# A change to a kernel

A Trainium2 kernel in raw Bass. Each change is traced through the code before it is run; then its result is given, and at the end why.

## The inputs

From the reference program:

~~~python
D_MODEL = 1024
BATCH = 1
SEQ = 256
DEPTH = 1
MEM_LEN = 256
MLA_NOPE = 128
MLA_ROPE = 64
MLA_V = 128
MLA_HEADS = D_MODEL // MLA_V
MLA_KV_RANK = 256
GLA_HEADS = 4
GLA_DK = D_MODEL // 2 // GLA_HEADS
GLA_DV = D_MODEL // GLA_HEADS
GLA_GATE_RANK = 16
GLA_GATE_NORMALIZER = 16.0
GLA_CHUNK = 64
MEM_HEADS = 4
MEM_DQK = 64
MEM_DV = D_MODEL // MEM_HEADS
N_BRANCHES = 3
D_FF = 4 * D_MODEL
ATTN_BLOCK = 128
ROPE_THETA = 10000.0
EPS = 1e-6
IN_SPLITS = (
    MLA_HEADS * (MLA_NOPE + MLA_ROPE),
    MLA_KV_RANK,
    MLA_ROPE,
    GLA_HEADS * GLA_DK,
    GLA_HEADS * GLA_DK,
    GLA_HEADS * GLA_DV,
    GLA_GATE_RANK,
    GLA_HEADS * GLA_DV,
    MEM_HEADS * MEM_DQK,
    N_BRANCHES * D_MODEL,
)
D_IN = sum(IN_SPLITS)
GRID_W = 64
CTX_LEN = 256
HEAD_DIM = 64
A_HEADS = 8
A_KV_HEADS = 2
A_GROUPS = A_HEADS // A_KV_HEADS
B_HEADS = 8
B_KV_HEADS = 2
B_GROUPS = B_HEADS // B_KV_HEADS
WINDOW = 128
BLOCK = 128
D_FF_2 = 2816
CONV_WIDTH = 3
LN_EPS = 1e-5
N_MOD = 6
def setup_inputs(seed=0):
    out = dict(first_inputs(seed))
    for name, value in second_inputs(seed + 1).items():
        if name != "x":
            out[name + "_2"] = value
    return out
def setup_inputs(seed=0):
    import zlib
    import numpy as np
    out = dict(_drawn_inputs(seed))
    spreads = {}
    factors = {'g_mix': 4.041,
     'b_gate': 8.0,
     'g_ckv': 8.0,
     'g_q_nope': 8.0,
     'g_k_nope': 8.0,
     'g_q_rope': 8.0,
     'g_k_rope': 8.0,
     'b_gla_gate': 8.0,
     'g_gla_out': 8.0,
     'g_mem': 8.0,
     'g_q_mem': 8.0,
     'g_k_mem': 8.0,
     'g_ffn': 3.334,
     'ctx_2': 8.0,
     'c_ctx_2': 6.141,
     'b_mod_2': 5.738,
     'b_in_2': 8.0,
     'attn_sink_2': 8.0,
     'q_norm_g_2': 8.0,
     'k_norm_g_2': 8.0,
     'w_branch_b_2': 2.958,
     'ln1_b_2': 2.876,
     'conv_b_2': 8.0,
     'ln2_b_2': 2.85}
    for name, (base, spread) in spreads.items():
        noise = np.random.default_rng([zlib.crc32(name.encode()), seed]).standard_normal(out[name].shape)
        drawn = base * np.exp(spread * noise) if base else spread * noise
        out[name] = jnp.asarray(drawn.astype(out[name].dtype))
    for name, factor in factors.items():
        out[name] = (out[name] * factor).astype(out[name].dtype)
    return out
~~~

## The kernel

This version passes the check below. Parts that the changes do not touch are left out, as marked.

~~~python
from contextlib import ExitStack
import numpy as np
import concourse.bass as bass
import concourse.mybir as mybir
F32 = mybir.dt.float32
F32R = mybir.dt.float32r
I32 = mybir.dt.int32
I8 = mybir.dt.int8
ALU = mybir.AluOpType
ACT = mybir.ActivationFunctionType
AX = mybir.AxisListType
P = 128
D = 1024
SEQ = 256
T = SEQ // P
KT = D // P
NEG = -1e30
EPS = 1e-6
H_MLA, NOPE, ROPE, V_MLA, KV_RANK = 8, 128, 64, 128, 256
# ... lines 20 to 36 left out
COLS = 512
AHEAD = 3
class Order:
    def __init__(self, eng, sem):
        self.eng, self.sem, self.n, self.i, self.per = eng, sem, 0, None, 0
    def done(self, ins):
        self.n += 1
        ins.then_inc(self.sem, 1)
        self.eng.wait_ge(self.sem, self.n if self.i is None else self.n + self.per * self.i)
    def enter(self, i, per):
        self.i, self.per, self.n0 = i, per, self.n
    def leave(self, times):
        assert self.n - self.n0 == self.per, (self.n - self.n0, self.per)
        self.n += self.per * (times - 1)
        self.i = None
def panels():
    out = [(f"MK{c}", KT, 1) for c in range(3)]
    out += [("AQ", KT, 2)]
    out += [(n, KT, 1) for n in ("CK", "GQ", "GK", "V0", "V1", "R0", "R1", "Q0", "Q1", "Q2", "G20", "G21")]
    out += [(f"UKV{c}", KV_RANK // P, 1) for c in range(4)]
    out += [(f"G{b}{c}", KT, 1) for b in (1, 0) for c in range(2)]
    out += [("WO0", KT, 1), ("WO1", KT, 1), ("CX", KT, 2)]
    out += [(f"WU{c}", KT, 1) for c in range(D_FF // COLS)]
    out += [("WD0", D_FF // P, 1), ("WD1", D_FF // P, 1)]
    out += [(f"IN{c}", KT, 1) for c in range(7)]
    out += [("BA0", KT // 2, 1), ("BA1", KT // 2, 1), ("BB0", KT // 2, 1), ("BB1", KT // 2, 1)]
    out += [("OUT0", KT, 1), ("OUT1", KT, 1)]
    out += [(f"UP{c}", KT, 2) for c in range(FF2 // (COLS // 2))]
# ... lines 65 to 67 left out
class Plan:
    def __init__(self):
        self.no, self.unit, self.landed, self.cols = {}, {}, [], []
        loads = [0] * RING
        for i, (name, kts, per_unit) in enumerate(panels()):
            self.no[name], self.unit[name] = i, len(self.landed)
            for u in range(len(self.landed), len(self.landed) + kts // UNIT):
                loads[u % RING] += 16 * per_unit
                self.landed.append(loads[u % RING])
                self.cols.append(NARROW.get(name, COLS))
        self.units = len(self.landed)
    def bank(self, name):
        return self.no[name] % 2, self.no[name] // 2
PLAN = Plan()
def uses(names, banks=2):
    return {n: (i % banks, i // banks) for i, n in enumerate(names)}
AB_KEYS, AB_QUERIES, AB_OUT = 12, 13, 18
AB_GATE = 2
MOD_CTX = 4
MOD_LOOP = 3
MOD_UNIT = 3
MOD_DOWN = (2, 8, 17, 21, 26)
MOD_TURN = (9, 14, 22, 27)
AB_STEPS = 2 * HEADS * T
AB_FILL = ["IN4", "IN5", "IN6", "BA0", "BA1"]
AB_LAST = 2
def ab_units(i):
    n, steps = (3 * KT + 2 * KT // 2) // UNIT - AB_LAST, AB_STEPS - 1
# ... lines 96 to 99 left out
def t_names():
# ... lines 101 to 112 left out
    out += g("oab", 4)[2:] + g("ym", 4) + g("gate2", 2) + g("x3", 4)
# ... lines 114 to 121 left out
            out.append(f"{name}.O{i - 1}")
        out += extra.get(i, [])
    return out
T_USE = uses(t_names())
S_USE = uses([f"MEM.{i}" for i in range(H_MEM)] + ["gla.0.0", "gla.0.1", "gla.off"]
             + [f"gla.{s}.{t}" for s in range(1, 8) for t in range(T)]
             + [f"MLA.{i}" for i in range(H_MLA)] + [f"AB.{i}" for i in range(2 * HEADS * T)])
LT_ORDER = ["me", "h", "y", "hc", "h2", "x2", "oab", "ym", "x3"]
class Room:
    LINE, END = 64, 229344
    def __init__(self, at):
        assert at % self.LINE == 0, at
        self.at = at
    def take(self, size):
        self.at += -(-size // self.LINE) * self.LINE
        assert self.at <= self.END, self.at
    def here(self, line=LINE):
        return Room(-(-self.at // line) * line)
def hybrid_kernel(nc, a, out):
    ctx = ExitStack()
    with ctx:
        def sem(name):
            return ctx.enter_context(nc.semaphore(name))
        def sb(name, shape, dt=F32, room=None):
            room = base if room is None else room
            v = nc.alloc_sbuf_tensor_at(name, shape, dt, offset=room.at)
            room.take(int(np.prod(shape[1:])) * (1 if dt is I8 else 4))
            return v
        base = Room(16512)
        acc = [ctx.enter_context(nc.psum_tensor(f"acc{i}", [P, T, COLS], F32)) for i in range(2)]
        tb = [ctx.enter_context(nc.psum_tensor(f"turned{i}", [P, COLS], F32)) for i in range(2)]
        sc = [ctx.enter_context(nc.psum_tensor(f"scores{i}", [P, COLS], F32)) for i in range(2)]
        raw = sb("raw", [P, RING, UNIT, COLS])
        whi = sb("whi", [P, RING, UNIT, COLS], F32R)
        wlo = sb("wlo", [P, RING, UNIT, COLS], F32R)
        x = sb("x_res", [P, T, D])
        lta = [sb(f"lta_{n}", [P, KT, SEQ], F32R) for n in ("hi", "lo")]
        ident = sb("ident", [P, P])
# ... lines 160 to 165 left out
        ln1c = sb("ln1c", [P, 16])
        x3c = sb("x3c", [P, 16])
        one_col = sb("one_col", [P, 1])
        sic = sb("sic", [P, 16])
        rot = sb("rot", [P, 2, T, 64])
        bias = sb("bias", [P, 2, COLS])
        wm = sb("wm", [P, KT // UNIT, UNIT, COLS])
        modrow = sb("modrow", [2, COLS])
        turn = sb("turn", [P, 2, COLS])
        prob = sb("prob", [P, 2, COLS])
        probT = sb("probT", [P, 2, COLS])
        work = sb("work", [P, T, D])
        stat = sb("stat", [P, 8, 16])
        soft = sb("soft", [P, 4, 10])
        gains = sb("gains", [P, 6 * 64 + DV_GLA + HEADS])
        ROWS, at = {}, 0
        for name, n in (("g_mem", 8), ("g_mix", 8), ("g_ffn", 8), ("g_ckv", 2), ("c_2", 8), ("c_ctx_2", 8),
                        ("g_q_nope", 1), ("g_k_nope", 1), ("b_gla_gate", 4), ("b_mod_2", 48)):
            ROWS[name] = (at, n)
            at += n
        assert at == 96
        def col(name, k=0, n=1):
            return vcol[:, ROWS[name][0] + k:ROWS[name][0] + k + n]
        GAIN, at = {}, 0
        for name, n in (("g_q_rope", 64), ("g_k_rope", 64), ("g_q_mem", 64), ("g_k_mem", 64), ("q_norm_g_2", 64),
                        ("k_norm_g_2", 64), ("g_gla_out", DV_GLA), ("attn_sink_2", HEADS)):
            GAIN[name] = gains[:, at:at + n]
            at += n
        shared = base.here(COLS)
        one = shared.here()
        arena = sb("arena", [P, 20736], F32, one)
        ckT = [sb(f"ckT_{n}", [P, 2, SEQ], F32R, one) for n in ("hi", "lo")]
        gmask = sb("gmask", [P, 7, P], I8, one)
        def ar(at, *shape):
            v = arena[:, at:at + int(np.prod(shape))]
            if len(shape) == 1:
                return v
            names = "abcd"[:len(shape)]
            return v.rearrange(f"p ({' '.join(names)}) -> p {' '.join(names)}", **dict(zip(names, shape)))
        o_mem = ar(0, T, D)
        r_gla = ar(2048, T, D)
        o_mla = ar(4096, T, D)
        gqT, gkT = ar(4096, H_GLA, SEQ), ar(5120, H_GLA, SEQ)
        mqT, mkT = ar(4096, 2, SEQ), ar(4608, 2, SEQ)
        decay = ar(6144, H_GLA, SEQ)
# ... lines 211 to 216 left out
        memx = ar(11264, T, D)
        attn = ar(11264, 3, H_GLA, P)
        og = ar(6144, T, H_GLA, DV_GLA)
        zb, ze = ar(11264, H_GLA, SEQ), ar(12288, H_GLA, SEQ)
        zflag = ar(13312, H_GLA * T, P)
        wg, aT = ar(14336, 512), ar(14848, SEQ)
        ck = ar(15360, T, 320)
        aq = ar(16000, T, 272)
        gv = ar(16544, T, D)
        gq, gk = ar(18592, T, 512), ar(19616, T, 512)
        gqd, gkd = ar(18592, H_GLA, SEQ), ar(19616, H_GLA, SEQ)
        qnT, knT = ar(15360, H_MLA, SEQ), ar(17408, H_MLA, SEQ)
        qrT, kpT = ar(19456, H_MLA // 2, SEQ), ar(20480, SEQ)
        kpe = work[:, 0, 512:768].rearrange("p (t c) -> p t c", t=T)
        room = ar(4096, T * H_MLA, NOPE)
        qh = ar(8192, T * H_MLA, NOPE + ROPE)
        kh = ar(11264, T * H_MLA, NOPE + V_MLA)[:, :, 0:NOPE]
        og_heads = ar(6144, T * H_GLA, DV_GLA)
        og_sq = probT[:].rearrange("p a b -> p (a b)").rearrange("p (h c) -> p h c", c=DV_GLA)
        vrow = [ar(4096 + 128 * i, 128) for i in range(3)]
        ltb = [sb(f"ltb_{n}", [P, KT, SEQ], F32R, shared) for n in ("hi", "lo")]
        last = shared.here()
        kvx = sb("kvx", [P, T, COLS], F32, shared)
        two = shared.here(COLS)
        msum = [work[:].rearrange("p t (j c) -> p (t j) c", c=COLS), turn]
        ff = [sb(f"ff_{n}", [P, D_FF // P, SEQ], F32R, two) for n in ("hi", "lo")]
        up = [prob, probT]
        later = shared.here(COLS)
        diag = sb("diag", [P, KT, P], F32, later)
        ones = sb("ones", [P, P], F32, later)
        gate_row = sb("gate_row", [P, D], F32, later)
        three = later.here()
        qkv = sb("qkv", [P, T, 1536], F32, three)
        qT = [sb(f"qT_{b}", [P, HEADS // 2, SEQ], F32, three) for b in "ab"]
        kT = [sb(f"kT_{b}", [P, KVH, 2 * SEQ], F32, three) for b in "ab"]
        kdup = sb("kdup", [P, 2, T, KVH * 2 * HD], F32, three)
        gate2 = sb("gate2", [P, T, 2 * D], F32, three)
        oab = sb("oab", [P, T, D], F32, three)
        ym = work
        four = later.here()
        lnrow = sb("lnrow", [P, 2, D], F32, four)
        four.take(Room.LINE)
        actT = [sb(f"act_{n}", [P, FT2, SEQ], F32R, four) for n in ("hi", "lo")]
        upv = [prob, probT]
        conv = [sb("conv", [P, 4, SEQ], F32, four)[:], work[:, 0].rearrange("p (j s) -> p j s", j=4)]
        sig = sb("sig", [P, 2, SEQ], F32, last)
        tap = sb("tap", [P, 4, 4], F32, last)
        landed = [sem(f"weights_landed{i}") for i in range(RING)]
        hi_ready, split_ready, unit_used = sem("hi_ready"), sem("split_ready"), sem("unit_used")
        panel_out = [sem(f"panel_out{i}") for i in range(2)]
        t_full = [sem(f"turned_full{i}") for i in range(2)]
        t_free = [sem(f"turned_free{i}") for i in range(2)]
        s_full = [sem(f"scores_full{i}") for i in range(2)]
        s_free = [sem(f"scores_free{i}") for i in range(2)]
        lt_hi, lt_ready = sem("stationary_hi"), sem("stationary_ready")
        soft_ready = sem("maxima_ready")
        mod_landed = [sem(f"mod_landed{i}") for i in range(KT // UNIT)]
# ... lines 274 to 287 left out
        def rope(eng, done, y1, y2, x1, x2, cos, sin, tmp):
# ... lines 289 to 293 left out
            done(eng.tensor_tensor(y2, y2, tmp, ALU.add))
        def heads(v, n):
            return v.rearrange("p (h c) -> p h c", h=n)
        def rope_2d(eng, done, dst, src, n, t, room):
# ... lines 298 to 301 left out
            rope(eng, done, quarter(dst, 0), quarter(dst, 1), quarter(src, 0), quarter(src, 1), *ang,
                 room[:, 0:32 * n].rearrange("p (h f c) -> p h f c", f=2, c=16))
# ... lines 304 to 315 left out
        def normed(t):
            room = oab[:, t, 512:1024]
# ... lines 318 to 357 left out
        def _(sp):
            for t in range(T):
                sp.dma_start(memx[:, t], a["mem"][t * P:(t + 1) * P, :]).then_inc(ev(f"mem{t}_landed"), 16)
            def bias_load(name):
                n = n_gate[name]
                sp.wait_ge(bias_used, n + 1)
# ... lines 364 to 371 left out
                sp.dma_start(bias[:, n % 2], src.partition_broadcast(P)).then_inc(bias_landed[n % 2], 16)
            def panel(name):
                for k in range(units_of(name)):
# ... lines 375 to 377 left out
                    sp.wait_ge(split_ready, u + 1)
# ... lines 379 to 387 left out
            for name in PLAN.no:
                if name.startswith("WU"):
                    if name == "WU0":
                        u0 = PLAN.unit[name]
                        with sp.Fori(0, D_FF // COLS) as c:
                            for k in range(KT // UNIT):
                                sp.wait_ge(split_ready, u0 + k + 1 + 4 * c)
                                sp.dma_start(raw[:, (u0 + k) % RING],
                                             rows(a["w_up"], k)[:, :, bass.ds(COLS * c, COLS)])\
                                  .then_inc(landed[(u0 + k) % RING], 16)
                elif name.startswith("UP"):
                    if name == "UP0":
                        u0 = PLAN.unit[name]
                        with sp.Fori(0, FF2 // 256) as c:
                            for k in range(KT // UNIT):
                                sp.wait_ge(split_ready, u0 + k + 1 + 4 * c)
                                for e in range(2):
                                    sp.dma_start(raw[:, (u0 + k) % RING, :, 256 * e:256 * e + 256],
# ... lines 406 to 409 left out
                if name == "MK0":
                    sp.dma_start(x[:], a["x"].rearrange("(t p) d -> p t d", p=P)).then_inc(ev("x_landed"), 16)
                    for row, (first, n) in list(ROWS.items())[1:]:
                        sp.dma_start(vrow[0][first:first + n, :], a[row].rearrange("(r c) -> r c", c=P))\
                          .then_inc(ev("rows_landed"), 16)
                if name == "MK1":
                    for k, src in enumerate((a["conv_w_2"][0], a["conv_w_2"][1], a["conv_w_2"][2], a["conv_b_2"])):
                        sp.dma_start(vrow[1 + k // 2][44 * (k % 2):44 * (k % 2) + 44, :],
                                     src.rearrange("(r c) -> r c", c=P)).then_inc(ev("conv_rows_landed"), 16)
                    for k, vec in enumerate(("ln1_g_2", "ln1_b_2")):
                        sp.dma_start(vrow[1][4 * FT2 + 8 * k:4 * FT2 + 8 * k + 8, :], a[vec].rearrange("(r c) -> r c", c=P))\
                            .then_inc(ev("conv_rows_landed"), 16)
                    sp.dma_start(stat[:, 7, 4:6].bitcast(I32), a["positions"].rearrange("(t p) -> p t", p=P),
                                  allow_slow_non_contiguous=True).then_inc(ev("pos_landed"), 16)
                if name == "G00":
                    b, k = T_USE["qr.1"]
                    sp.wait_ge(t_full[b], k + 1)
                    sp.dma_start(ar(8192, T, D), a["ctx_2"].rearrange("(t p) d -> p t d", p=P))\
                      .then_inc(ev("ctx_landed"), 16)
                if name == "OUT1":
                    b, k = T_USE["ym.3"]
                    sp.wait_ge(t_full[b], k + 1)
                    for i, v in enumerate(("ln1_g_2", "ln1_b_2")):
                        sp.dma_start(lnrow[:, i], a[v].partition_broadcast(P)).then_inc(ev("ln1_landed"), 16)
                if name == "UP10":
                    sp.wait_ge(ev("x3_residual"), 1)
                    for i, v in enumerate(("ln2_g_2", "ln2_b_2")):
                        sp.dma_start(lnrow[:, i], a[v].partition_broadcast(P)).then_inc(ev("ln2_landed"), 16)
            for t in range(T):
                sp.wait_ge(ev("y_ready"), t + 1)
                sp.dma_start(out[t * P:(t + 1) * P, :], x[:, t, :]).then_inc(stored, 16)
            sp.wait_ge(stored, 16 * T)
        @block.gpsimd
        def _(pool):
            order = Order(pool, pool_order)
            order.done(pool.memset(ident[:], 0.0))
            pool.affine_select(out=ident[:], in_=ident[:], compare_op=ALU.not_equal, fill=1.0, base=0,
# ... lines 447 to 451 left out
            pool.affine_select(out=keep_past[:], in_=keep_past[:], compare_op=ALU.is_ge, fill=NEG, base=0,
                               pattern=[[-1, P]], channel_multiplier=1)
            pool.affine_select(out=keep_next[:], in_=keep_next[:], compare_op=ALU.is_ge, fill=NEG, base=0,
                               pattern=[[1, P]], channel_multiplier=-1).then_inc(ev("keeps_ready"), 1)
            freq = ar(13568, 64)
            for i in range(32):
                f = np.float32(1.0) / (np.float32(10000.0) ** np.float32(2 * i / np.float32(ROPE)))
                pool.memset(freq[:, i:i + 1], float(np.float32(f)))
            for i in range(16):
                f = np.float32(10000.0) ** (-np.float32(i) / np.float32(16))
                ins = pool.memset(freq[:, 32 + i:64:16], float(np.float32(f)))
            order.done(ins)
            for half in range(P // GRID_W):
# ... lines 465 to 467 left out
                order.done(pool.iota(stat[lane, 7, 2:3].bitcast(I32), pattern=[[0, 1]], base=0, channel_multiplier=1))
            pool.sem_inc(ev("grid_ready"), 1)
            for n, s in enumerate((64, 32, 16, 8, 4, 2, 1)):
                odd = gmask[:, n, :].rearrange("p (m e w) -> p m e w", e=2, w=s)[:, :, 1, :]
                order.done(pool.memset(odd, 1))
                order.done(pool.affine_select(out=odd, in_=odd, compare_op=ALU.is_ge, fill=0.0, base=0,
# ... lines 474 to 514 left out
            pool.wait_ge(t_full[b], k + 1)
            pool.memset(ones[:], 1.0).then_inc(ev("ones_ready"), 1)
# ... lines 517 to 530 left out
            pool.wait_ge(t_full[b], k + 1)
# ... lines 532 to 537 left out
            pool.wait_ge(t_full[b], k + 1)
# ... lines 539 to 542 left out
            def conv_product(c, i=None):
# ... lines 544 to 547 left out
                pool.tensor_tensor(cv[:, 2:4], cv[:, 2:4], sig[:], ALU.mult).then_inc(ev("conv_prod"), 1)
                pool.wait_ge(ev("conv_hi"), c + 1 + 2 * d)
                hi, lo = (v[:, 2 * c:2 * c + 2, :] if i is None else v[:, bass.ds(4 * i + 2 * c, 2), :] for v in actT)
                pool.tensor_tensor(lo, cv[:, 2:4], hi.bitcast(F32), ALU.subtract).then_inc(conv_mul, 1)
# ... lines 552 to 560 left out
        def _(pe):
            pe.sem_inc(unit_used, RING)
            def unit(name, k, lhs, n=COLS, first_kt=None, i=None, per=0):
# ... lines 564 to 566 left out
                last = k == units_of(name) - 1
# ... lines 568 to 584 left out
            def t_begin(name):
                b, k = T_USE[name]
                pe.wait_ge(t_free[b], k + 1)
# ... lines 588 to 603 left out
            def attend(name, n, scores, blocks, values, fill_a=None, fill_b=None, after=None):
# ... lines 605 to 608 left out
                for i in range(n + 1):
                    if i + 1 < n:
                        score(i + 1)
                    if i < n:
# ... lines 613 to 617 left out
                        for j in range(blocks):
                            ins = pe.transpose(bank[:, P * j:P * j + P],
                                               prob[:, (STEPS[name][0] + i) % 2, P * j:P * j + P], ident[:])
# ... lines 621 to 623 left out
                    if i >= 1:
                        b, k = T_USE[f"{name}.PT{i - 1}"]
                        pe.wait_ge(t_free[b], k + 2)
# ... lines 627 to 630 left out
            def mod_panel(c):
                bank, full = t_begin(f"mod.{c}")
                if c == 0:
                    pe.wait_ge(ev("sic_ready"), 1)
                pe.wait_ge(mod_free, 4 * c + 4)
                for k in range(KT // UNIT):
                    pe.wait_ge(mod_landed[k], 16 * (c + 1))
                    for kk in range(UNIT):
                        kt = UNIT * k + kk
                        ins = pe.matmul(bank[0:2, :], sic[:, kt:kt + KT + 1:KT], wm[:, k, kk],
                                        start=(kt == 0), stop=(kt == KT - 1))
                    ins.then_inc(mod_free if kt < KT - 1 else full, 1)
            def mod_turn(c):
                b, k = T_USE[f"mod.{c}"]
                pe.wait_ge(t_free[b], k + 2)
                bank, full = t_begin(f"modt.{c}")
                for j in range(4):
                    ins = pe.transpose(bank[:, 2 * j:2 * j + 2], modrow[:, P * j:P * j + P], ident[0:2, 0:2])
                ins.then_inc(full, 1)
            def lt_wait(name, g=3):
                pe.wait_ge(lt_ready, lt_done(name, g))
            def vectors(g, src, n):
                bank, full = t_begin(f"vec.{g}")
                pe.transpose(bank[:, 0:n], src[0:n, :], ident[0:n, 0:n]).then_inc(full, 1)
            pe.wait_ge(ev("ident_ready"), 1)
# ... lines 656 to 660 left out
            panel("MK0", ltb, 256, new="me")
            pe.wait_ge(ev("rows_landed"), 16 * (len(ROWS) - 1))
            vectors(1, vrow[0], 96)
            panel("MK1", ltb)
# ... lines 665 to 667 left out
            for k in range(4):
# ... lines 669 to 672 left out
                unit("MK2", k, ltb)
# ... lines 674 to 678 left out
            for t in range(T):
                ins = pe.transpose(bank[:, P * t:P * t + P], aq[:, t, 0:P], ident[:])
            ins.then_inc(full, 1)
            panel("GQ", lta)
            b, k = T_USE["aT"]
            pe.wait_ge(t_free[b], k + 2)
# ... lines 685 to 699 left out
            for name in ("mqT", "mkT"):
                b, k = T_USE[name]
                pe.wait_ge(t_free[b], k + 2)
# ... lines 703 to 722 left out
            for g in ("gqT.0", "gqT.1", "gkT.0", "gkT.1"):
                b, k = T_USE[g]
                pe.wait_ge(t_free[b], k + 2)
# ... lines 726 to 797 left out
            for g in ("kn.2", "kn.3"):
                b, k = T_USE[g]
                pe.wait_ge(t_free[b], k + 2)
# ... lines 801 to 833 left out
            def up_turn(c, i=None):
                pe.wait_ge(up_done, c + 1 + (2 * i if i is not None else 0))
                for g in range(2):
                    b, k = T_USE[f"WU{c}.{g}"]
                    pe.wait_ge(t_free[b], k + 1 + (2 * i if i is not None else 0))
# ... lines 839 to 842 left out
                    ins.then_inc(t_full[b], 1)
# ... lines 844 to 863 left out
            for c in range(2):
                for k in range(D_FF // P // UNIT):
# ... lines 866 to 877 left out
                    if c == 0 and k % 2 == 0:
                        for g in range(2):
                            b, n = T_USE[f"WU{k // 2}.{g}"]
                            pe.wait_ge(t_free[b], n + 2)
# ... lines 882 to 912 left out
            def turned(*names):
                for g in names:
                    b, k = T_USE[g]
                    pe.wait_ge(t_free[b], k + 2)
# ... lines 917 to 983 left out
            for k in range(4):
                if k == 2:
                    turn_tokens("ym", ym, ready="ym_ready", per=1, groups=(2, 3))
                lt_wait("ym", k)
# ... lines 988 to 991 left out
            def conv_turn(c, i=None):
                s, k = PLAN.bank(f"UP{c}")
                pe.wait_ge(panel_out[s], k + 2 + (i if i is not None else 0))
                for g in range(2):
                    b, k = T_USE[f"UP{c}.{g}"]
                    pe.wait_ge(t_free[b], k + 1 + (2 * i if i is not None else 0))
# ... lines 998 to 1001 left out
                    ins.then_inc(t_full[b], 1)
# ... lines 1003 to 1019 left out
        def _(act):
            order = Order(act, act_order)
            def split(u, i=None, per=0, landings=0):
                s = u % RING
                du = per * i if i is not None else 0
                act.wait_ge(landed[s], PLAN.landed[u] + (landings * i if i is not None else 0))
# ... lines 1026 to 1040 left out
            def lt_act(name, lt, groups=range(4), before=None):
                for g in groups:
# ... lines 1043 to 1045 left out
                    act.wait_ge(t_free[b], k + 2)
# ... lines 1047 to 1051 left out
            def t_out(name, dst, n=COLS, scale=1.0, parts=None):
                b, k = T_USE[name]
                act.wait_ge(t_full[b], k + 1)
                act.activation(dst, tb[b][0:(parts or P), 0:n], ACT.Copy, scale=scale).then_inc(t_free[b], 1)
            def attend(name, n, exps, at_scores, at_turn, blocks, after=None):
# ... lines 1057 to 1063 left out
                for i in range(n):
                    ahead(at_turn(i))
                    if i >= 2:
                        b, k = T_USE[f"{name}.O{i - 2}"]
                        act.wait_ge(t_full[b], k + 1)
# ... lines 1069 to 1150 left out
            act.wait_ge(t_full[b], k + 1)
# ... lines 1152 to 1190 left out
            act.wait_ge(t_free[b], k + 2)
# ... lines 1192 to 1197 left out
            act.activation(room, kh, ACT.Square).then_inc(ev("kk_sq"), 1)
# ... lines 1199 to 1238 left out
            def up_hi_of(c, i=None):
                d = 2 * i if i is not None else 0
                for g in range(2):
                    b, k = T_USE[f"WU{c}.{g}"]
                    act.wait_ge(t_full[b], k + 1 + d)
                    ft = 4 * c + 2 * g
                    dst = ff[0][:, ft:ft + 2, :] if i is None else ff[0][:, bass.ds(8 * i + ft, 2), :]
                    act.copy(dst.rearrange("p a b -> p (a b)"), tb[b][:]).then_inc(up_hi, 1)
            def up_relu(c, i=None):
                s, _ = PLAN.bank(f"WU{c}")
                panel_wait(f"WU{c}", 8 * i if i is not None else 0)
# ... lines 1250 to 1327 left out
            def conv_of(c, i=None):
# ... lines 1329 to 1331 left out
                for j in range(4):
                    b, k = T_USE[f"UP{c}.{j // 2}"]
                    act.wait_ge(t_full[b], k + 1 + 2 * d)
                    act.activation(cv[:, j], tb[b][:, 256 * (j % 2):256 * (j % 2) + 256], ACT.Identity,
                                   bias=tap[:, 3, j:j + 1], scale=tap[:, 1, j:j + 1]).then_inc(conv_lin, 1)
                b, k = T_USE[f"UP{c}.0"]
                act.wait_ge(t_free[b], k + 2 + 2 * d)
                act.activation(sig[:], cv[:, 0:2], ACT.Sigmoid).then_inc(conv_sig, 1)
# ... lines 1340 to 1344 left out
            def upv_out(c, i=None):
                s, _ = PLAN.bank(f"UP{c}")
                panel_wait(f"UP{c}", 8 * i if i is not None else 0)
# ... lines 1348 to 1367 left out
        def _(dve):
# ... lines 1369 to 1373 left out
            dve.sem_inc(mod_free, KT // UNIT)
            dve.sem_inc(bias_used, 2)
            def split(u, i=None, per=0):
                s = u % RING
                dve.wait_ge(hi_ready, u + 1 + (per * i if i is not None else 0))
# ... lines 1379 to 1404 left out
            def lt_dve(name, lt, scale=None, shift=None, groups=range(4), between=None):
# ... lines 1406 to 1410 left out
                for g in groups:
                    b, k = T_USE[f"{name}.{g}"]
                    if lt_done(name, g) > 2:
                        dve.wait_ge(lt_ready, lt_done(name, g) - 2)
                    dve.wait_ge(t_full[b], k + 1)
                    if scale is None:
                        ins = dve.tensor_copy(turn[:, g % 2], tb[b][:])
                    else:
                        for kk in range(2):
                            half, c = slice(256 * kk, 256 * kk + 256), 2 * g + kk
                            if shift is None:
                                ins = dve.tensor_scalar(turn[:, g % 2, half], tb[b][:, half], scale[:, c:c + 1], None,
                                                        ALU.mult)
                            else:
                                ins = dve.tensor_scalar(turn[:, g % 2, half], tb[b][:, half], scale[:, c:c + 1],
                                                        shift[:, c:c + 1], ALU.mult, ALU.add)
                    ins.then_inc(t_free[b], 1)
# ... lines 1428 to 1432 left out
            def spread(v, n):
                return v.unsqueeze(2).broadcast_to([P, v.shape[1], n])
            def squares(src, scratch, dst):
                done(dve.tensor_tensor(scratch, src, src, ALU.mult))
                done(dve.tensor_reduce(dst, scratch, AX.X, ALU.add))
            def var(view, n, eps=EPS):
                return dve.tensor_scalar(view, view, 1.0 / n, eps, ALU.mult, ALU.add)
            def inverse(name, view):
                dve.wait_ge(ev(f"{name}_std"), 1)
                done(dve.reciprocal(view, view))
            def mod_row(c):
                b, k = T_USE[f"mod.{c}"]
                dve.wait_ge(t_full[b], k + 1)
                dve.tensor_copy(modrow[:], tb[b][0:2, :]).then_inc(t_free[b], 1)
                dve.sem_inc(mod_free, 1)
            def mod_sum_tile(total, kt, c):
                w, factor = wm[:, kt // UNIT, kt % UNIT], sic[:, kt:kt + 1]
                if kt % UNIT == 0:
                    dve.wait_ge(mod_landed[kt // UNIT], 16 * (c + 1))
                if kt == 0:
                    done(dve.tensor_scalar(total, w, factor, None, ALU.mult))
                else:
                    done(dve.scalar_tensor_tensor(total, w, factor, total, ALU.mult, ALU.add))
                if kt % UNIT == UNIT - 1:
                    dve.sem_inc(mod_free, 1)
                if kt == KT - 1:
                    dve.sem_inc(mod_sum, 1)
            def mod_sums(c, pos):
                n = c - MOD_CTX
                if n >= MOD_LOOP + 2:
                    b, k = T_USE[f"mod.{c - 2}"]
                    dve.wait_ge(t_full[b], k + 1)
                for kt in range(KT):
                    if kt % UNIT == 0:
                        ahead(pos + kt // UNIT)
                    mod_sum_tile(msum[1][:, n % 2], kt, c)
            def mod_out(c):
                b, k = T_USE[f"mod.{c}" if c >= MOD_CTX else f"modt.{c}"]
                dve.wait_ge(t_full[b], k + 1)
                m = tb[b][:, 0:8].rearrange("p (j e) -> p j e", e=2)
                if c < 4:
                    done(dve.tensor_tensor(modx[:, 4 * c:4 * c + 4], m[:, :, 1], col("b_mod_2", 4 * c, 4), ALU.add))
                dve.tensor_tensor(modc[:, 4 * c:4 * c + 4], m[:, :, 0], col("b_mod_2", 4 * c, 4), ALU.add)\
                    .then_inc(t_free[b], 1)
                dve.wait_ge(t_free[b], k + 2)
            def attend(name, n, maxima, sums, weigh, at_scores, at_turn, after=None):
# ... lines 1479 to 1485 left out
                for i in range(n + 1):
# ... lines 1487 to 1493 left out
                    if i >= 1:
                        b, k = T_USE[f"{name}.O{i - 1}"]
                        dve.wait_ge(t_full[b], k + 1)
                        weigh(i - 1, soft[:, (STEPS[name][0] + i - 1) % 4, 8:10], tb[b]).then_inc(t_free[b], 1)
                    if after:
                        after(i)
            def vectors(g):
                b, k = T_USE[f"vec.{g}"]
                dve.wait_ge(t_full[b], k + 1)
                if g < 2:
                    first, n = ((0, 8), (8, 88))[g]
                    done(dve.tensor_copy(vcol[:, first:first + n], tb[b][:, first:first + n]))
                else:
                    if g == 2:
                        done(dve.tensor_copy(ln1c[:], tb[b][:, 4 * FT2:4 * FT2 + 16]))
                    done(dve.tensor_copy(ccol[:, 2 * (g - 2):2 * (g - 2) + 2],
                                         tb[b][:, 0:4 * FT2].rearrange("p (a c) -> p a c", a=2)))
                dve.sem_inc(t_free[b], 1)
            vectors(0)
            lt_dve("me", ltb, col("g_mem", 0, 8), between=lambda g: ahead(g - 2))
            for name, s in (("me", 0), ("h", 1)):
                ahead(2 + s)
                dve.wait_ge(ev(f"{name}_sum"), T)
                dve.tensor_scalar(stat[:, s, 2:4], stat[:, s, 0:2], 1.0 / D, EPS, ALU.mult, ALU.add)\
# ... lines 1518 to 1522 left out
            for t in range(T):
                dve.tensor_scalar(work[:, t], x[:, t], stat[:, 1, 2 + t:3 + t], None, ALU.mult)\
                   .then_inc(ev("h_scaled"), 1)
            ahead(PLAN.unit["MK1"])
            vectors(1)
            dve.sem_inc(ev("vec_ready"), 1)
            ahead(PLAN.unit["MK1"] + 2)
            dve.wait_ge(ev("grid_ready"), 1)
            dve.wait_ge(ev("pos_landed"), 16)
            done(dve.tensor_copy(stat[:, 7, 6:8], stat[:, 7, 4:6].bitcast(I32)))
            done(dve.tensor_copy(stat[:, 7, 8:9], stat[:, 7, 2:3].bitcast(I32)))
            freq = ar(13568, 64)
            for t in range(T):
                for first, n, p in ((0, 32, stat[:, 7, 6 + t:7 + t]), (32, 16, stat[:, 7, t:t + 1]),
                                    (48, 16, stat[:, 7, 8:9])):
                    done(dve.tensor_scalar(angle[:, t, first:first + n], freq[:, first:first + n], p, None, ALU.mult))
            magic = 1.5 * 2.0 ** 23
            done(dve.tensor_scalar(turns, angle, float(1 / (2 * np.pi)), magic, ALU.mult, ALU.add))
            done(dve.tensor_scalar(turns, turns, magic, None, ALU.subtract))
            rest = 2 * np.pi
            for bits in (5, 14, 23, 60):
                part = float(np.float32(np.floor(rest * 2.0 ** bits) / 2.0 ** bits)) if bits < 60 else \
                    float(np.float32(rest))
                rest -= part
                done(dve.scalar_tensor_tensor(angle, turns, -part, angle, ALU.mult, ALU.add))
            pi = float(np.nextafter(np.float32(np.pi), np.float32(0)))
            done(dve.tensor_scalar(rot[:, 0], angle, pi, -pi, ALU.min, ALU.max))
            done(dve.scalar_tensor_tensor(turns, rot[:, 0], -1.0, rot[:, 0], ALU.mult, ALU.max))
            dve.tensor_scalar(rot[:, 1], turns, -1.0, float(np.pi / 2), ALU.mult, ALU.add)\
# ... lines 1552 to 1569 left out
            b, k = T_USE["h.3"]
            dve.wait_ge(t_full[b], k + 1)
# ... lines 1572 to 1585 left out
            for g in range(2):
                b, k = T_USE[f"z.{g}"]
                dve.wait_ge(t_full[b], k + 1)
# ... lines 1589 to 1591 left out
                ins.then_inc(t_free[b], 1)
                dve.wait_ge(t_free[b], k + 2)
# ... lines 1594 to 1616 left out
            dve.wait_ge(t_full[b], k + 1)
# ... lines 1618 to 1620 left out
            ins.then_inc(t_free[b], 1)
            dve.wait_ge(t_free[b], k + 2)
# ... lines 1623 to 1716 left out
            for g in ("gqT.0", "gqT.1", "gkT.0", "gkT.1"):
                b, k = T_USE[g]
                dve.wait_ge(t_free[b], k + 2)
# ... lines 1720 to 1780 left out
            def mix(c):
                part, half = slice(COLS * c, COLS * c + COLS), H_MLA // 2
                for h in (half * (c + 1) - 2, half * (c + 1) - 1):
                    b, k = T_USE[f"MLA.O{h}"]
                    dve.wait_ge(t_free[b], k + 2)
# ... lines 1786 to 1815 left out
            def up_square(c, i=None):
                s, k = PLAN.bank(f"WU{c}")
                dve.wait_ge(panel_out[s], k + 2 + (i if i is not None else 0))
                dve.tensor_tensor(up[c % 2][:], up[c % 2][:], up[c % 2][:], ALU.mult).then_inc(up_done, 1)
            def up_lo(c, i=None):
                for g in range(2):
                    b, _ = T_USE[f"WU{c}.{g}"]
                    ft = 4 * c + 2 * g
                    dve.wait_ge(up_hi, 2 * c + g + 1 + (4 * i if i is not None else 0))
                    hi, lo = (v[:, ft:ft + 2, :] if i is None else v[:, bass.ds(8 * i + ft, 2), :] for v in ff)
                    dve.tensor_tensor(lo.rearrange("p a b -> p (a b)"), tb[b][:],
                                      hi.bitcast(F32).rearrange("p a b -> p (a b)"), ALU.subtract)\
                        .then_inc(t_free[b], 1)
# ... lines 1829 to 1955 left out
            def layer_norm_sums(name, src):
                for g in range(2):
# ... lines 1958 to 1960 left out
                    dve.wait_ge(t_free[b], k + 2)
                    for t in range(T):
# ... lines 1963 to 1969 left out
                        if g == 1:
                            dve.tensor_scalar(stat[:, 1, 2 + t:3 + t], stat[:, 1, 8 + t:9 + t], stat[:, 1, 10 + t:11 + t],
                                              -1.0 / D, ALU.add, ALU.mult).then_inc(ev(f"{name[1]}_mean"), 1)
                dve.wait_ge(ev(f"{name[1]}_mean"), T)
            def layer_norm_var(name):
                dve.wait_ge(ev(f"{name}_sum"), T)
                var(stat[:, 1, 4:6], D, LN_EPS).then_inc(ev(f"{name}_var"), 1)
            layer_norm_sums(("gate1", "ln1"), "OUT")
            for g in range(2):
                b, k = T_USE[f"gate2.{g}"]
                dve.wait_ge(t_full[b], k + 1)
                dve.tensor_copy(gate_row[:, COLS * g:COLS * g + COLS], tb[b][:]).then_inc(t_free[b], 1)
# ... lines 1982 to 1989 left out
            def taps(c, i=None):
                v = ccol[:].rearrange("p v (g f) -> p v g f", g=2)
                v = v[:, :, :, 2 * c:2 * c + 2] if i is None else v[:, :, :, bass.ds(4 * i + 2 * c, 2)]
                dve.tensor_copy(tap[:].rearrange("p v (g f) -> p v g f", g=2), v).then_inc(ev("tap_ready"), 1)
            def conv_taps(c, i=None):
                d, cv = i if i is not None else 0, conv[c % 2]
                for pair in range(2):
# ... lines 1997 to 2004 left out
                    dve.sem_inc(t_free[b], 1)
# ... lines 2006 to 2040 left out
def build(nc, shapes):
    views = {}
    for name in _INS:
        shape, dt = shapes[name]
# ... lines 2045 to 2056 left out
~~~

## The check

Each version is built for the chip and then run in the instruction-level simulator with its race detector on. The run must end, and the outputs must be finite and agree with the reference within bounds. A version can fail by a data race, a semaphore race, a deadlock, NaN or inf, wrong values, a read of memory that it has not written, or a refusal by the build. The simulator fills memory that was never written with NaN and refuses most reads of bytes that still belong to an earlier tile.

## Change 1, to the kernel above

~~~diff
--- before.py
+++ after.py
@@ -426,9 +426,7 @@
                     sp.wait_ge(t_full[b], k + 1)
                     sp.dma_start(ar(8192, T, D), a["ctx_2"].rearrange("(t p) d -> p t d", p=P))\
                       .then_inc(ev("ctx_landed"), 16)
-                if name == "OUT1":
-                    b, k = T_USE["ym.3"]
-                    sp.wait_ge(t_full[b], k + 1)
+                if name == "IN3":
                     for i, v in enumerate(("ln1_g_2", "ln1_b_2")):
                         sp.dma_start(lnrow[:, i], a[v].partition_broadcast(P)).then_inc(ev("ln1_landed"), 16)
                 if name == "UP10":
~~~

### Trace

1. The diff has one hunk, in the `sp` block.
   - The trigger for the two `lnrow` loads moves from panel `OUT1` to panel `IN3`.
   - The lines `b, k = T_USE["ym.3"]` and `sp.wait_ge(t_full[b], k + 1)` go away.
   - Touched: the SBUF buffer `lnrow`, the event `ln1_landed`, and a dropped wait on `t_full`. No shape, PSUM bank or operand changes.

2. Does the new trigger fire, once, with the same count? `panels()` adds `[(f"IN{c}", KT, 1) for c in range(7)]`, so `IN3` is a key of `PLAN.no`. It is met once, after IN0, IN1 and IN2 and before IN4 to IN6, the BA/BB panels, OUT0 and OUT1. Two DMAs of +16 each still reach `ln1_landed`, so the final value stays 32. No wait loses its increment, and removing an `sp` wait adds no cycle. A hang is not produced here.

3. Where does `lnrow` lie? Offsets are counted from `shared` before `ltb`.
   - `ltb` is two tensors of KT*SEQ*4 = 8192 bytes, so `shared` is at 16384.
   - `kvx` is T*COLS*4 = 4096 bytes, so `shared` is at 20480.
   - `later = shared.here(COLS)` starts at 20480, since `COLS` alignment of 512 holds for both.
   - `diag` is 4096, `ones` 512 and `gate_row` 4096, so `later` is at 29184.
   - `three = later.here()` and, after tensors taken from `three` only, `four = later.here()` both give 29184.

   `lnrow` [P, 2, D] occupies 29184 to 37376. `qkv` [P, T, 1536] occupies 29184 to 41472. The overlap is all of `qkv[:, 0, :]` (6144 bytes) and `qkv[:, 1, 0:512]` (2048 bytes).

4. Does `ff` share these bytes too? `two = shared.here(COLS)` is also 20480, and `ff_hi` is 32*256*4 = 32768 bytes, reaching 53248. `lnrow` therefore also covers `ff_hi` from byte 8704 to 16896, that is ft 8.5 to 16.5. WD0 and WD1 read `ff`.

5. When is `qkv` live? Its width of 1536 equals three panels of 512, IN0 to IN2. `gate2`, of width 2048, matches the four panels IN3 to IN6. `AB_FILL = ["IN4", "IN5", "IN6", "BA0", "BA1"]` interleaves those later panels with the AB attention steps, which work on queries, keys and values derived from `qkv`. The exact copies and value reads are in omitted lines. The panel order still puts the production of `qkv` around the very place where the load now sits.

6. What orders the load at its new place? On `sp`, before it, stand only the panel loads' waits, of which the printed one is `sp.wait_ge(split_ready, u + 1)`. That wait says an earlier weight unit was split, so a `raw` slot is free. Splitting is done by ACT and DVE on `raw`, `whi` and `wlo`. It does not say that PE has consumed the panel, nor that all of `qkv` has been evacuated or read. Loads run ahead of the matmuls by the ring.
   - First case: the load lands before IN2 is copied out. The copy then writes `qkv` over `lnrow`.
   - Middle case: it lands during rope or normalisation of `qkv`, and overwrites row 0's q, k and v.
   - Last case: it lands during the AB attention, whose inputs are still being taken.

   No printed increment is waited on by `sp` that follows the last `qkv` access.

7. Could the writers of `qkv` wait for the load instead? The event `ln1_landed` serves the layer norm after OUT. A wait on it before the `qkv` copies would contradict the passing version, where the load itself waits for `t_full` of `ym.3`. That transpose is made after the AB attention and the branch sums, so such a wait would hang there. Hence no reverse order exists for `qkv` copies against the DMA either.

8. Was the removed wait the closing line? `ym.3` is turned in the loop `if k == 2: turn_tokens("ym", ...)`, late in the second block, after `oab`. Its `t_full` increment came after attention had finished with `qkv`. The removed line thus ordered those reads before the `lnrow` write. The later `IN3` place is before all of it. The Trainium skill states that DMA and engine accesses to SBUF use separate ports and that ordering comes from semaphores alone, so nothing in the hardware orders them.

9. Weighing. Space and operand legality are unchanged, since the same DMA runs to the same address. Wrong values would also follow: either `qkv` gets LayerNorm gains, or `lnrow` gets projections. The unordered write against the `qkv` writes and reads exists on every schedule and is what the race detector meets first. The forecast is a data race on the bytes shared by `lnrow` and `qkv`, possibly reported first against `ff_hi`.

Verdict before the run: it fails with a data race (chance of passing: 2 in 100).

### Result

The version failed with a data race.

~~~text
RaceCondition: Single-core race (core 0)
WRITE(qkv_89) without proper synchronization with prior op WRITE(lnrow_97) that updates ln1_landed to 32, but this WRITE only waited on ln1_landed >= 0. The prior op is SDMA packets on HWDGE queue of SP (qSPDynamicHW) engines 0,1,2,3,4,5,6,7,8,9,10,11,12,13,14,15 (#217 on engine 0).
Prior Instruction I-488 :  SP DMACopy out=[dt.float32@lnrow_97_set+1024:[[2048, 128], [1, 1024]]] in=[dt.float32@in_ln1_b_2_set:[[0, 128], [1, 1024]]] queue=qSPDynamicHW mode=Copy oob_is_err=True cce_op=AluOpType.bypass single_packet=False ant_dge_precooked=True  update:S[ln1_landed]+=16
Current Instruction I-8454 : DVE TensorTensor wait:S[bias_landed1]>=80 out=[dt.float32@qkv_89_set+1024:[[3072, 128], [1536, 2], [1, 512]]] in=[dt.float32@acc1_set:[[1024, 128], [1, 1024]], dt.float32@bias_67_set+512:[[1024, 128], [0, 2], [1, 512]]] op=AluOpType.add  update:S[panel_out1]++1
~~~

## Trying a fix

Steps 3 and 6 found it: I-488 fills `lnrow_97`, and I-8454 writes `qkv_89` over it with `ln1_landed >= 0`. The early load needs bytes outside `qkv`. `wm` qualifies once all modulation reads end: 4 initial plus 12 times 4 increments make `mod_free` 52.

~~~diff
--- before.py
+++ after.py
@@ -170,4 +170,5 @@
         rot = sb("rot", [P, 2, T, 64])
         bias = sb("bias", [P, 2, COLS])
+        mod_room = base.here()
         wm = sb("wm", [P, KT // UNIT, UNIT, COLS])
         modrow = sb("modrow", [2, COLS])
@@ -255,6 +256,6 @@
         ym = work
         four = later.here()
-        lnrow = sb("lnrow", [P, 2, D], F32, four)
-        four.take(Room.LINE)
+        lnrow = sb("lnrow", [P, 2, D], F32, mod_room)
+        four.take(2 * D * 4 + Room.LINE)
         actT = [sb(f"act_{n}", [P, FT2, SEQ], F32R, four) for n in ("hi", "lo")]
         upv = [prob, probT]
@@ -428,4 +429,5 @@
                       .then_inc(ev("ctx_landed"), 16)
                 if name == "IN3":
+                    sp.wait_ge(mod_free, 4 * (D_MOD // COLS) + 4 if False else 4 * (ROWS["b_mod_2"][1] // 4) + 4)
                     for i, v in enumerate(("ln1_g_2", "ln1_b_2")):
                         sp.dma_start(lnrow[:, i], a[v].partition_broadcast(P)).then_inc(ev("ln1_landed"), 16)
~~~

The load no longer touches `qkv` or `ff`, and its wait on `mod_free` follows the last reads of `wm`. `four.take` reserves the old 8192 bytes, so `actT` and `conv` keep their offsets and the total does not grow. The risks are a left-out later use of `wm`, which would race, and a final `mod_free` below 52 before IN3, which would hang. The printed modulation schedule makes both unlikely. Chance of passing: 77 in 100.

The patched version passed the check.

The pass bears out `wm` as a home for `lnrow` and shows that `mod_free` reaches 52; the patched version was not run on a chip. The race is cured, and the load stays at `IN3`. The total of 52 and the end of `wm`'s use were guesses at left-out lines: the "printed modulation schedule" shows only parts of them. In the new wait the branch before `if False else` is dead, and `D_MOD` appears nowhere else in print; plain 52 would do.

## Why change 1 failed

Bytes shared by two buffers may be written by a DMA for the later one only when a wait, a chain of waits or an explicit drain orders the write after the engines' last access to those bytes for the earlier one. Before the change, the load stood at `OUT1` behind `t_full` of `ym.3`, which likely comes after the last use of `qkv` (those uses are left out). The change drops that wait, and the message shows the load into `lnrow` unordered with a later write of `qkv`.

A chip could be harmed too. The Trainium skill's overview page calls unsynchronised access to the same memory a real hazard, and `qkv` data written over landed gains or biases would feed LayerNorm (not run).

The trace in hindsight. The forecast was right. Steps 3 and 6 decided it. The recount agrees: 16384 + 4096 + 4096 + 512 + 4096 = 29184, with ends at 37376 and 41472. Step 6's first case is the order reported, for one copy: the message names columns 1024 to 1535 of `qkv`, which fit IN2, and the load of `ln1_b_2`. It does not show that the copies of IN0 and IN1 were unordered too.

One sentence of step 6 is false: before the `IN3` load `sp` does not pass panel waits alone, since at `G00` it also waits on `t_full` for `qr.1`, and `bias_load` has a printed wait on `bias_used`. The `qr.1` wait is not one on `qkv`. The lines that call `bias_load` and those that raise `bias_used` beyond its first 2 are left out, so that wait may follow earlier copies into `qkv`, but the message shows that no wait covers I-8454. The forecast stands. Step 9's "possibly reported first against `ff_hi`" did not come about: the message names `qkv`. Whether `ff_hi` was also unordered stays open, because the patched version moves `lnrow` off both buffers at once.

Steps 5 and 8 rested on left-out lines for the last use of `qkv`, and step 4 for the reads by WD0 and WD1. Step 8's claim that the removed line ordered those reads rests on left-out lines as well. The message confirms step 7: the `qkv` write waits on no `ln1_landed` increment.

To carry over. When a DMA into a buffer that shares bytes with an earlier one is issued sooner, compute both byte ranges and find the wait, or the chain of waits, that puts it after the earlier buffer's last access to the shared bytes. A wait that frees weight-ring slots does not show that by itself.
